# A change to a kernel

A Trainium2 kernel in raw Bass. Each change is traced through the code before it is run; then its result is given, and at the end why.

## The inputs

From the reference program:

~~~python
D_MODEL = 1024
BATCH = 1
SEQ = 2048
DEPTH = 1
D_MIX = D_MODEL
HEAD_DIM = 64
W_A = D_MIX // 4
W_B = D_MIX // 4
W_C = D_MIX - W_A - W_B
N_HEADS_A = W_A // HEAD_DIM
N_Q_HEADS = W_C // HEAD_DIM
GQA_GROUP = 4
N_KV_HEADS = N_Q_HEADS // GQA_GROUP
KV_W = N_KV_HEADS * HEAD_DIM
CHUNK = 128
CONV_WIDTH = 31
CONV_PAD = CONV_WIDTH // 2
WINDOW = 128
BLOCK = 128
N_BUCKETS = 32
MAX_DISTANCE = 128
LN_EPS = 1e-5
NEG_INF = -1e30
DEEPNORM_ALPHA = (2 * DEPTH) ** 0.25
DEEPNORM_BETA = (8 * DEPTH) ** -0.25
SPLITS = (W_A, W_A, W_A,
          W_B, W_B, W_B,
          W_C, KV_W, KV_W, W_C)
D_IN = 3 * W_A + 3 * W_B + 2 * W_C + 2 * KV_W
ATTN_WIDTH = 3 * D_MODEL // 4
N_ATTN_HEADS = ATTN_WIDTH // HEAD_DIM
CONV_WIDTH_2 = D_MODEL - ATTN_WIDTH
MIX_WIDTH = ATTN_WIDTH + CONV_WIDTH_2
IN_WIDTH = 4 * ATTN_WIDTH + 4 * CONV_WIDTH_2
CONV_K = 3
DILATED_PATTERNS = ((128, 1), (512, 4), (2048, 16))
ROPE_THETA = 10000.0
NORM_EPS = 1e-6
_drawn_inputs = setup_inputs
def setup_inputs(seed=0):
    out = dict(first_inputs(seed))
    for name, value in second_inputs(seed + 1).items():
        if name != "x":
            out[name + "_2"] = value
    return out
def setup_inputs(seed=0):
    import zlib
    import numpy as np
    out = dict(_drawn_inputs(seed))
    spreads = {}
    factors = {'gmlp_ln_g': 7.308,
     'gmlp_ln_b': 8.0,
     'b_spatial': 3.601,
     'conv_b': 8.0,
     'conv_ln_g': 6.17,
     'conv_ln_b': 8.0,
     'attn_sink': 64.0,
     'rel_bias': 3.238,
     'norm_pre_g_2': 3.735,
     'norm_post_g_2': 46.444}
    for name, (base, spread) in spreads.items():
        noise = np.random.default_rng([zlib.crc32(name.encode()), seed]).standard_normal(out[name].shape)
        drawn = base * np.exp(spread * noise) if base else spread * noise
        out[name] = __import__('jax').numpy.asarray(drawn.astype(out[name].dtype))
    for name, factor in factors.items():
        out[name] = (out[name] * factor).astype(out[name].dtype)
    return out
~~~

## The kernel

This version passes the check below. Parts that the changes do not touch are left out, as marked.

~~~python
import itertools
import concourse.bass as bass
from concourse import mybir
F32 = mybir.dt.float32
FR = mybir.dt.float32r
FH = mybir.dt.float16
BF = mybir.dt.bfloat16
ALU = mybir.AluOpType
ACT = mybir.ActivationFunctionType
S, D = 2048, 1024
NT = S // 128
NEG = -1e30
LN_EPS = 1e-5
# ... lines 14 to 19 stand in the diff
class Sem:
    def __init__(self, h):
        self.h, self.n, self.base = h, 0, 0
    def up(self, by=1):
        self.n += by
        return self.h, by
    def at(self, k):
        return self, (self.base + k if k > 0 else 0)
    def now(self):
        return self, self.n
# ... lines 30 to 32 left out
    def wait_ge(self, sem, value):
        if self.seen.get(sem, 0) < value:
            self.seen[sem] = value
            self.e.wait_ge(sem.h, value)
def two_block_program(nc, A, out, ctx, stack):
    pe, act, dve, pool, sp = (Engine(e) for e in (nc.tensor, nc.scalar, nc.vector, nc.gpsimd, nc.sync))
# ... lines 39 to 42 left out
    def sem(name):
        if name not in named:
            kind = kind_of(name)
            old = spare.get(kind)
            named[name] = old.pop() if old else Sem(ctx.enter_context(nc.semaphore(f"{name}_{next(serial)}")))
            named[name].base = named[name].n
        return named[name]
    def sems(name, n):
        return [sem(f"{name}{i}") for i in range(n)]
# ... lines 52 to 66 left out
    def scratch(name, shape, dt=F32):
        return nc.dram_tensor("scr_" + name, shape, dt, kind="Internal").ap()
    def f(ap):
        return ap.bitcast(F32)
    def sb(name, shape, dt=F32, scope=ctx):
        return scope.enter_context(nc.sbuf_tensor(name, shape, dt))
    def sbs(name, n, shape, dt=F32, scope=ctx):
        return [sb(f"{name}{i}", shape, dt, scope) for i in range(n)]
    banks = [ctx.enter_context(nc.psum_tensor(f"bank{i}", [128, 512], F32)) for i in range(8)]
    bank_free = [(sem("p_mm"), 0)] * 8
    class Banks:
        def __init__(self, ids):
            self.ids, self.n = ids, 0
        def take(self, freed):
            b = self.ids[self.n % len(self.ids)]
            self.n += 1
            before, bank_free[b] = bank_free[b], freed
            return banks[b], before
    ident = sb("ident", [128, 128])
    sink = sb("sink", [128, 8])
    gT = sb("gT", [128, 8])
    bT = sb("bT", [128, 8])
    g2T = sb("g2T", [128, 8])
# ... lines 90 to 92 left out
    cw2 = sb("cw2", [128, 2, 3])
# ... lines 94 to 97 left out
    FIRST, REST = (c_first, 48), (c_rest, 128)
    POWER = (g_set, 1)
    def sp_first_constants():
        for dst, src in ((ident[:], A["c_ident"]), (gT[:], A["ln_in_g"].rearrange("(t p) -> p t", p=128)),
                         (bT[:], A["ln_in_b"].rearrange("(t p) -> p t", p=128))):
            nc.sync.dma_start(dst, src, allow_slow_non_contiguous=True).then_inc(*c_first.up(16))
    def sp_other_constants():
        pairs = [(sink[:], A["attn_sink"].partition_broadcast(128).rearrange("p a h -> p (a h)")),
                 (g2T[:], A["norm_pre_g_2"].rearrange("(t p) -> p t", p=128)),
                 (bs[:], A["b_spatial"][0].rearrange("h i -> i h")),
                 (cb[:], A["conv_b"][0].rearrange("(c p) -> p c", p=128))]
# ... lines 109 to 111 left out
        for dst, src in pairs:
# ... lines 113 to 115 left out
        ins = None
# ... lines 117 to 186 left out
    def norm_stage(tag, scope, src, gain, shift, gain_ready, x_ready, late, xh, xl, keep, wts, outs, heads, ones):
# ... lines 188 to 199 left out
        vr = sbs(f"{tag}vr", 2, [128, 512], F32, scope)
# ... lines 201 to 205 left out
        work = [("load", 0)]
# ... lines 207 to 219 left out
        for item in work:
# ... lines 221 to 235 left out
        def sp_fetch(g):
            for t in range(4):
# ... lines 238 to 245 stand in the diff
                dve.wait_ge(*x_in[t].at(16 * (g + 1)))
# ... lines 247 to 250 left out
                dve.wait_ge(*d_st.now())
# ... lines 252 to 413 left out
        d_z, d_cg, d_tap, d_si, d_ug, d_row = sem("d_z"), sem("d_cg"), sem("d_tap"), sem("d_si"), sem("d_ug"), sem("d_row")
        fbuf, tbuf = sbs("s1s", 3, [128, 512], F32, scope), sbs("s1st", 2, [128, 512], F32, scope)
        ain, acc = sb("ain", [128, S + 30], scope=scope), sb("acc", [128, S], scope=scope)
# ... lines 417 to 419 left out
        work, taps, n_bias, n_conv, n_ug = [], [], 0, -1, -1
# ... lines 421 to 444 left out
        for at, item in enumerate(work):
# ... lines 446 to 616 left out
        d_si, d_st, d_nm, d_ws, d_vl, d_sp, d_cb = (sem("d_" + n) for n in ("si", "st", "nm", "ws", "vl", "sp", "cb"))
# ... lines 618 to 624 left out
        rows = {n: sb("row" + n, [128, 256], scope=scope) for n in ("ag", "ab", "cg", "cb")}
        work, open_ = [], [["ws", 0, 0]]
# ... lines 627 to 656 left out
        for at, item in enumerate(work):
# ... lines 658 to 750 left out
                    nc.vector.scalar_tensor_tensor(fbuf[i % 2][:], tbuf[t][:], 1.0, plan["bank", 1, i][0][:], ALU.add, ALU.mult).then_inc(*d_si.up())
# ... lines 752 to 867 left out
        kT = [sb(f"kT{n}", [128, S], FR, scope) for n in ("A", "B", "l")]
# ... lines 869 to 872 left out
        sm, pr = sbs("sm", 3, [128, 384], F32, scope), sbs("pr", 5, [128, 384], F32, scope)
        pth, ptl = sbs("pth", 4, [128, 384], FH, scope), sbs("ptl", 4, [128, 384], FH, scope)
        mx = sbs("mx", 3, [128, 5, 8], F32, scope)
        wo = OutWeights("wo", scope, A["w_out"][0], 128, 1, wo_hi, wo_lo)
        q_in, g_in, k_in, b_in, v_in = sems("q", 2), sems("cg", 3), sems("k1", 4), sems("b1", 4), sems("v1", 4)
        p_s, p_pt, p_o = sem("p_s"), sem("p_pt"), sem("p_o")
        a_ph, a_ex, a_sk = sem("a_ph"), sem("a_ex"), sem("a_sk")
        d_mx, d_pl, d_nm, d_y, d_ns = sem("d_mx"), sem("d_pl"), sem("d_nm"), sem("d_y"), sem("d_ns")
        g_y, g_w = sem("g_y"), sem("g_w")
        wo.split_by(g_w, 2)
        N = 8 * NT
        units = []
        sbk, tbk, obk = Banks([0, 1, 2, 3]), Banks([4, 5]), Banks([6, 7])
# ... lines 886 to 1052 left out
    def project_stage(scope, Y, wo):
# ... lines 1054 to 1057 left out
        xr = sbs("xr", 5, [128, D], F32, scope)
        st, mv, rs = sb("stP", [128, 5, 12], scope=scope), sb("mvP", [128, 5, 2], scope=scope), sb("rsP", [128, 5], scope=scope)
        y_in, x_in, x_out, c_in, x_last = sems("yin", 3), sems("xr", 5), sems("xo", 5), sem("ld0"), sem("x1last")
        p_tr, p_mm = sem("p_tr"), sem("p_mm")
        a_yh = sem("a_yh")
        d_yl, d_rs, d_z, d_st, d_fn = sem("d_yl"), sem("d_rs"), sem("d_z"), sem("d_st"), sem("d_fn")
        g_bc, g_rs, g_pw, g_fn = sem("g_bc"), sem("g_rs"), sem("g_pw"), sem("g_fn")
        tbk, mbk = Banks([0, 1, 2, 3]), Banks([4, 5, 6, 7])
        t_bank, m_bank = {}, {}
        for n in range(NT):
# ... lines 1068 to 1073 stand in the diff
                pe.wait_ge(*before)
                pe.wait_ge(*y_in[n % 3].at(16 * (n // 3 + 1)))
                for c in range(4):
                    src = yin[n % 3][:, 128 * c:128 * c + 128] if h == 0 else Y[:, n, 128 * c:128 * c + 128]
                    ins = nc.tensor.transpose(bank[:, 128 * c:128 * c + 128], src, ident[:])
                ins.then_inc(*p_tr.up())
        def pe_program():
            pe_turn(0)
            for n in range(NT):
# ... lines 1083 to 1086 left out
                for h in range(2):
# ... lines 1088 to 1091 left out
                    products(bank[:], lambda c: (yh[:, c, :], yl[:, c, :]), lambda c: (wo.hi[:, c, cs], wo.lo[:, c, cs]), 8).then_inc(*p_mm.up())
        def act_program():
            for n in range(NT):
                for h in range(2):
                    act.wait_ge(*p_tr.at(2 * n + h + 1))
# ... lines 1097 to 1103 stand in the diff
        def dve_turn(n):
# ... lines 1105 to 1170 left out
        def sp_program():
# ... lines 1172 to 1175 left out
            sp_fetch(2)
# ... lines 1177 to 1183 stand in the diff
        pool_program()
# ... lines 1185 to 1191 stand in the diff
        p_mm, a_q, a_qh, d_rp, d_ql = sem("p_mm"), sem("a_q"), sem("a_qh"), sem("d_rp"), sem("d_ql")
        hbuf, lbuf = sbs("s2sh", 2, [128, 512], FR, scope), sbs("s2sl", 2, [128, 512], FR, scope)
        cosT, sinT = sb("cosT", [128, S], scope=scope), sb("sinT", [128, S], scope=scope)
        qf, qr = sbs("qf", 3, [128, 512], F32, scope), sbs("qr", 2, [128, 512], F32, scope)
        bk, tiles = Banks(range(8)), []
        for n in range(6):
            dst, r0, scale = ((q2h, q2l), 256 * n, -0.125) if n < 3 else ((k2h, k2l), 256 * (n - 3), 1.0)
# ... lines 1199 to 1203 left out
        N = len(tiles)
# ... lines 1205 to 1220 left out
        def act_split(m):
            act.wait_ge(*d_rp.at(3 * m + 3))
            act.wait_ge(*h_out[m % 2].at(16 * (m // 2)))
            act.wait_ge(*d_ql.at(m - 1))
            nc.scalar.activation(hbuf[m % 2][:], qf[m % 3][:], ACT.Copy).then_inc(*a_qh.up())
# ... lines 1226 to 1242 stand in the diff
        def sp_store(m):
            x = tiles[m]
            dh, dl = (d[x["r"]:x["r"] + 128, x["c"]:x["c"] + 512] for d in x["dst"])
            sp.wait_ge(*a_qh.at(m + 1))
            nc.sync.dma_start(dh, f(hbuf[m % 2][:])).then_inc(*h_out[m % 2].up(16))
# ... lines 1248 to 1268 left out
    def gate_stage(scope, wts, first, xh, xl):
        begin()
        s_out, h_out, l_out = sems("sf", 3), sems("sh", 2), sems("sl", 2)
        p_mm = sem("p_mm")
        a_hc, a_t, a_bh = sem("a_hc"), sem("a_t"), sem("a_bh")
# ... lines 1274 to 1280 stand in the diff
        for n, (what, c) in enumerate(kinds):
# ... lines 1282 to 1295 left out
        def pe_program():
            for x in tiles:
# ... lines 1298 to 1300 left out
                pe_dense(x["kind"], x["step"], x["g"], first + x["n"], wts, xh, xl, bank).then_inc(*p_mm.up())
        def act_program():
# ... lines 1303 to 1312 stand in the diff
                    nc.scalar.activation(tbuf[x["t"]][:], bank[:], ACT.Tanh, scale=0.5).then_inc(*a_t.up())
                    if what == "bt":
# ... lines 1315 to 1317 left out
                        nc.scalar.activation(hbuf[(k - 1) % 2][:], tbuf[x["t"]][:], ACT.Copy).then_inc(*a_bh.up())
        def dve_program():
            for x in tiles:
                bank, what, k, c = x["bank"][0], x["what"], x["k"], x["c"]
# ... lines 1322 to 1341 stand in the diff
                    nc.vector.tensor_tensor(acc[:, s:s + 512], bank[:], acc[:, s:s + 512], ALU.mult).then_inc(*d_bg.up())
                elif what == "bt":
                    tb, hb, lb = tbuf[x["t"]], hbuf[(k - 1) % 2], lbuf[(k - 1) % 2]
                    dve.wait_ge(*a_t.at(x["tk"]))
                    nc.vector.scalar_tensor_tensor(tb[:], tb[:], 1.0, bank[:], ALU.add, ALU.mult).then_inc(*d_bs.up())
# ... lines 1347 to 1378 left out
        pe_program()
# ... lines 1380 to 1402 stand in the diff
            nb = NT // d
            for g in range(16):
# ... lines 1405 to 1410 stand in the diff
            t = len(mixes)
            mixes.append(dict(j=j, q=quarter, final=final, by=by, t=t))
            mixing.append([t, [None] * delay + ["A"] + [None] * (3 if j < 5 else 0) + list("BCDEFG")])
        def mix_on(most, list_):
            for entry in mixing[:most]:
                part_ = entry[1].pop(0)
                if part_:
                    list_.append(("mix", entry[0], part_))
                if part_ == "G":
                    mixed[mixes[entry[0]]["j"], mixes[entry[0]]["q"]] = entry[0]
                if not entry[1]:
                    mixing.remove(entry)
        pair_parts, loading = [], []
        work += [("pair", 0, 4, k) for k in range(10)] + [("values", 0)] + [("pair", 0, 4, k) for k in range(10, 40)]
        def step(s):
# ... lines 1426 to 1431 left out
            if 0 <= s - 4 < N:
                work.append(("rest", s - 4))
            if 0 <= s - 6 < N:
# ... lines 1435 to 1457 stand in the diff
        def fetch_on(s_):
            while (5, s_ // 4) not in mixed:
                mix_on(2, later)
# ... lines 1461 to 1464 left out
        for n in range(NT):
# ... lines 1466 to 1469 left out
            if n + 2 < NT:
                fetch_on(n + 2)
            later.append(("project", n))
# ... lines 1473 to 1479 stand in the diff
        OPS = {"B": 3, "D": 5, "F": 4, "G": 6}
# ... lines 1481 to 1491 stand in the diff
                x = units[item[1]]
                if x["g"] % 2 == 0:
                    on_act = x["d"] < 16 and x["g"] % 4 == 2
                    n_row[not on_act] += 1
                    o_bank = obk.take(a_row.at(n_row[0]) if on_act else d_row.at(n_row[1]))
# ... lines 1497 to 1503 stand in the diff
                if part_ == "A":
                    m["slot"], m["k"] = len(mix_order) % 2, len(mix_order)
# ... lines 1506 to 1509 left out
                if part_ in OPS:
                    mix_n[m["by"]] += OPS[part_]
                    after[item[1], part_] = (g_mix if m["by"] == "pool" else d_mix).at(mix_n[m["by"]])
                if part_ == "G":
# ... lines 1514 to 1530 stand in the diff
            src = [kept[m["j"] % 2][:, 4 * m["q"]:4 * m["q"] + 4, :], c[:, :, 0, :], c[:, :, 1, :]]
            heads = [x[:, :, 0:130].rearrange("p t (h c) -> p t h c", h=2) for x in src]
            return src, heads, ce[k][:, 3], [ce[k][:, n] for n in range(3)], cd[k]
        def mix_ops(eng, e, m, part_, done):
# ... lines 1535 to 1554 left out
            elif part_ == "G":
# ... lines 1556 to 1562 left out
                e.tensor_tensor(V[0], V[0], V[2], ALU.add).then_inc(*done.up())
                gv = gt[m["slot"]][:].rearrange("p t (h c) -> p t h c", h=2)
                eng.wait_ge(*done.now())
                eng.wait_ge(*g_in[m["slot"]].at(16 * (m["k"] // 2 + 1)))
                e.tensor_tensor(gv, V[0], gv, ALU.mult).then_inc(*done.up())
        def mix_dst(m):
            return y2[512 * m["q"]:512 * m["q"] + 512, 128 * m["j"]:128 * m["j"] + 128].rearrange("(t p) c -> p t c", p=128)
        def pe_unit(item):
# ... lines 1571 to 1590 stand in the diff
                w, p = x["w"], pr[u % 4]
                bank, before = x["t"]
                pe.wait_ge(*before)
                pe.wait_ge(*a_ex.at(2 * u + 2))
                for hh in range(2):
                    for c in range(x["nk"]):
                        ins = nc.tensor.transpose(bank[:, w * hh + 128 * c:w * hh + 128 * c + 128], p[:, hh, 128 * c:128 * c + 128], ident[:])
# ... lines 1598 to 1617 left out
        def act_unit(item):
# ... lines 1619 to 1636 left out
            elif item[0] == "mix" and item[2] == "C":
                m = mixes[item[1]]
                act.wait_ge(*after[item[1], "B"])
                nc.scalar.activation(ce[m["slot"]][:, 0:3], ce[m["slot"]][:, 0:3], ACT.Exp).then_inc(*a_mix.up())
        def dve_unit(item):
            if item[0] == "scores":
                u, x = item[1], units[item[1]]
                w, row = x["w"], row_of(x)
# ... lines 1645 to 1653 stand in the diff
                w = 2 * x["w"]
                dve.wait_ge(*a_ph.at(u + 1))
                nc.vector.scalar_tensor_tensor(ptl[u % 3][:, 0:w], x["t"][0][:, 0:w], PSCALE, pth[u % 3][:, 0:w], ALU.mult, ALU.subtract).then_inc(*d_pl.up())
# ... lines 1657 to 1662 left out
            elif item[0] == "mix":
                m, part_ = mixes[item[1]], item[2]
                src, _, M, _, _ = mix_views(m)
                if part_ == "B":
# ... lines 1667 to 1673 left out
                    dve.wait_ge(*d_min.now())
                    nc.vector.tensor_tensor(M, M, src[2][:, :, 130:132], ALU.min).then_inc(*d_min.up())
                elif part_ == "E":
                    dve.wait_ge(*after[item[1], "D"])
                    nc.vector.reciprocal(M, M).then_inc(*d_rec.up())
# ... lines 1679 to 1685 stand in the diff
                    if item[2] == "G":
                        pool.wait_ge(*after[item[1], "G"])
                        nc.gpsimd.dma_start(mix_dst(m), gt[m["slot"]][:]).then_inc(*yp[m["slot"]].up(16))
        def sp_unit(item):
            if item[0] == "pair":
                _, j, parts, k = item
                c, hh, part_ = k // 10, k % 10 // 5, k % 5
                cols = slice(S // parts * c, S // parts * c + S // parts)
                done = q0_in[c] if parts > 1 else qk_in[j % 2]
                rows, own, buf = slice(128 * j + 64 * hh, 128 * j + 64 * hh + 64), slice(64 * hh, 64 * hh + 64), qk[j % 2]
                half = slice(64 * (part_ // 2), 64 * (part_ // 2) + 64)
# ... lines 1697 to 1703 stand in the diff
                    nc.sync.dma_start(f(buf[2 + hh][half, cols]), k2h[rows, cols]).then_inc(*done.up(16))
# ... lines 1705 to 1742 stand in the diff
            elif item[0] == "mix" and item[2] == "G" and mixes[item[1]]["by"] == "dve":
# ... lines 1744 to 1755 stand in the diff
        wait_all(hand_over([g_mix, *yp, *cm_in, *g_in]))
        scope.__exit__(None, None, None)
        with stack() as sc:
# ... lines 1759 to 1762 left out
            xr, ybuf = sbs("x2r", 3, [128, D], F32, sc), sbs("yo", 3, [128, D], F32, sc)
# ... lines 1764 to 1852 left out
            def sp_out(item):
                if item[0] == "fetch":
# ... lines 1855 to 1861 left out
                    for dst, src in zip(yt[n % 3], (c2h, c2l)):
                        nc.sync.dma_start(f(dst[:, 6:8, :]), src[:, rows].rearrange("(c p) s -> p c s", p=128)).then_inc(*t_in[n % 3].up(16))
                    sp.wait_ge(*g_y2.at(n - 2))
                    nc.sync.dma_start(xr[n % 3][:], x1[rows, :]).then_inc(*x_in[n % 3].up(16))
                elif item[0] == "split" and item[1] + 2 < wp.n:
                    wp.sp_load(item[1] + 2)
# ... lines 1868 to 1874 stand in the diff
                sp_out(item)
# ... lines 1876 to 1895 left out
    x1 = scratch("x1", [S, D])
    toep, biasd = scratch("toep", [8, 512]), scratch("biasd", [128, 8, 384])
    q2h, q2l = scratch("q2h", [768, S]), scratch("q2l", [768, S])
    k2h, k2l = scratch("k2h", [768, S]), scratch("k2l", [768, S])
# ... lines 1900 to 1906 stand in the diff
    AU, AV, AG, BA, BB, BG, CQ, CK, CV, CG = 0, 256, 512, 768, 1024, 1280, 1536, 2048, 2176, 2304
# ... lines 1908 to 1918 left out
    def queries(p0):
        def dst(i):
            r, c = 128 * (p0 + i // 4), 512 * (i % 4)
            return qh[r:r + 128, c:c + 512], ql[r:r + 128, c:c + 512]
        return dst
    with stack() as sc:
# ... lines 1925 to 1931 stand in the diff
            wait_all(hand_over())
        with stack() as s2:
            spatial_stage(s2, wts, 9, xh, xl)
            wait_all(hand_over())
    with stack() as s1:
        Y = sb("Y", [128, NT, 512], scope=s1)
        wo_hi, wo_lo = (sb("wo" + n, [128, 8, D], FR, s1) for n in "hl")
        with stack() as sc:
# ... lines 1940 to 1946 stand in the diff
    chunks2 += [chunk("f", [(H2, 128), (C2, 128)]), chunk("f", [(B2, 128), (GC2, 128)]), chunk("n", [(G2, 256)]),
                chunk("f", [(H2 + 128, 128), (C2 + 128, 128)]), chunk("f", [(B2 + 128, 128), (GC2 + 128, 128)]),
                chunk("n", [(G2 + 256, 256)]), chunk("n", [(G2 + 512, 256)])]
    def values(c):
        return lambda i: v23[256 * i:256 * i + 256, 4 * VW * c:4 * VW * c + 4 * VW].rearrange("(u p) c -> p u c", p=128)
    with stack() as sc:
# ... lines 1953 to 1959 stand in the diff
            wait_all(hand_over())
        with stack() as s2:
# ... lines 1962 to 2002 left out
~~~

## The check

Each version is built for the chip and then run in the instruction-level simulator with its race detector on. The run must end, and the outputs must be finite and agree with the reference within bounds. A version can fail by a data race, a semaphore race, a deadlock, NaN or inf, wrong values, a read of memory that it has not written, or a refusal by the build. The simulator fills memory that was never written with NaN and refuses most reads of bytes that still belong to an earlier tile.

## Change 1, to the kernel above

~~~diff
--- before.py
+++ after.py
@@ -14,6 +14,7 @@
 RMS_EPS = 1e-6
 DEEPNORM = 2 ** 0.25
 PATTERNS = (1, 4, 16)
+STRIPES = {1: 16, 4: 4, 16: 1}
 PSCALE = 1024.0
 VW = 194
 PW = 132
@@ -238,8 +239,9 @@
                 r = (4 * g + t) * 128
                 if g > 0:
                     sp.wait_ge(*p_tr.at(8 * g))
-                elif x_ready is not None:
-                    sp.wait_ge(*x_ready[t])
+                elif t == 0:
+                    for token in x_ready:
+                        sp.wait_ge(*token)
                 nc.sync.dma_start(xs[t][:], src[r:r + 128, :]).then_inc(*x_in[t].up(16))
         def dve_scale(g):
             for t in range(4):
@@ -1068,6 +1070,8 @@
             for h in range(2):
                 t_bank[n, h] = tbk.take(d_yl.at(2 * n + h + 1))
                 m_bank[n, h] = mbk.take(d_z.at(2 * n + h + 1))
+        def x1_rows(n):
+            return x1.rearrange("(r t l) c -> t l r c", r=16, t=NT)[n]
         def pe_turn(n):
             for h in range(2):
                 bank, before = t_bank[n, h]
@@ -1097,7 +1101,7 @@
                     act.wait_ge(*p_mm.at(2 * (n - 2)))
                     nc.scalar.activation(yt[n % 3][0][:, 4 * h:4 * h + 4, :], t_bank[n, h][0][:].rearrange("p (k s) -> p k s", k=4), ACT.Copy).then_inc(*a_yh.up())
             act.wait_ge(*d_fn.at(NT + 2))
-            nc.scalar.dma_start(x1[128 * (NT - 1):S, :], xr[(NT - 1) % 5][:]).then_inc(*x_last.up(16))
+            nc.scalar.dma_start(x1_rows(NT - 1), xr[(NT - 1) % 5][:]).then_inc(*x_last.up(16))
         def dve_residual(n):
             dve.wait_ge(*x_in[n % 5].at(16 * (n // 5 + 1)))
             nc.vector.tensor_scalar(xr[n % 5][:], xr[n % 5][:], mu_in[:, n:n + 1], rs_in[:, n:n + 1], ALU.subtract, ALU.mult).then_inc(*d_rs.up())
@@ -1177,7 +1181,7 @@
             for n in range(NT):
                 if n > 0:
                     sp.wait_ge(*g_fn.at(2 * n))
-                    nc.sync.dma_start(x1[128 * (n - 1):128 * n, :], xr[(n - 1) % 5][:]).then_inc(*x_out[(n - 1) % 5].up(16))
+                    nc.sync.dma_start(x1_rows(n - 1), xr[(n - 1) % 5][:]).then_inc(*x_out[(n - 1) % 5].up(16))
                 if n + 3 < NT:
                     sp_fetch(n + 3)
         sp_program()
@@ -1185,7 +1189,7 @@
         dve_program()
         act_program()
         pe_program()
-        return [(x_out[t], x_out[t].base + 16) for t in range(4)]
+        return [s.now() for s in (*x_out, x_last)]
     def rope_stage(scope, wts, first, xh, xl):
         begin()
         h_out, l_out, r_in, c_in = sems("sh", 2), sems("sl", 2), sems("qr", 2), sem("ld0")
@@ -1226,17 +1230,18 @@
         def dve_program():
             for m in range(N):
                 x = tiles[m]
-                c, q, r = x["c"], qf[m % 3], qr[m % 2]
+                q, r = (b[:].rearrange("p (r l) -> p r l", r=4) for b in (qf[m % 3], qr[m % 2]))
+                cos, sin = (b[:].rearrange("p (l r) -> p r l", r=16)[:, 4 * x["g"]:4 * x["g"] + 4, :] for b in (cosT, sinT))
                 dve.wait_ge(*a_q.at(m + 1))
                 dve.wait_ge(*r_in[m % 2].at(64 * (m // 2 + 1)))
                 dve.wait_ge(*c_in.at(32))
-                nc.vector.tensor_tensor(q[:], q[:], cosT[:, c:c + 512], ALU.mult).then_inc(*d_rp.up())
-                nc.vector.tensor_tensor(r[:], r[:], sinT[:, c:c + 512], ALU.mult).then_inc(*d_rp.up())
+                nc.vector.tensor_tensor(q, q, cos, ALU.mult).then_inc(*d_rp.up())
+                nc.vector.tensor_tensor(r, r, sin, ALU.mult).then_inc(*d_rp.up())
                 dve.wait_ge(*d_rp.now())
-                nc.vector.tensor_tensor(q[:], q[:], r[:], ALU.add).then_inc(*d_rp.up())
+                nc.vector.tensor_tensor(q, q, r, ALU.add).then_inc(*d_rp.up())
                 dve.wait_ge(*a_qh.at(m + 1))
                 dve.wait_ge(*l_out[m % 2].at(16 * (m // 2)))
-                nc.vector.scalar_tensor_tensor(lbuf[m % 2][:], q[:], 1.0, f(hbuf[m % 2][:]), ALU.mult, ALU.subtract).then_inc(*d_ql.up())
+                nc.vector.scalar_tensor_tensor(lbuf[m % 2][:], qf[m % 3][:], 1.0, f(hbuf[m % 2][:]), ALU.mult, ALU.subtract).then_inc(*d_ql.up())
         def pool_program():
             for n in range(6):
                 wts.pool_split(first + n + 1)
@@ -1274,7 +1279,8 @@
         d_z, d_hc, d_cv, d_bg, d_bs, d_bl, d_si = (sem("d_" + n) for n in ("z", "hc", "cv", "bg", "bs", "bl", "si"))
         fbuf, tbuf = sbs("s3s", 3, [128, 512], F32, scope), sbs("s3st", 2, [128, 512], F32, scope)
         hbuf, lbuf = sbs("s3sh", 2, [128, 512], FR, scope), sbs("s3sl", 2, [128, 512], FR, scope)
-        uin, acc = sb("uin", [128, S + 2], scope=scope), sb("acc2", [128, S], scope=scope)
+        uin, acc = sb("uin", [128, 18, 128], scope=scope), sb("acc2", [128, S], scope=scope)
+        taps = uin[:].rearrange("p r l -> p (r l)")
         kinds = (("hc", 0), ("bg", 0), ("gate", 0), ("hc", 1), ("bg", 1), ("gate", 1), ("gate", 2))
         bk, tiles, t_n, t_free = Banks(range(8)), [], 0, [(p_mm, 0)] * 2
         count = dict.fromkeys(("ha", "hd", "ba", "bt", "gate"), 0)
@@ -1303,10 +1309,10 @@
             for x in tiles:
                 bank, what, k = x["bank"][0], x["what"], x["k"]
                 if what == "ha":
-                    s = 2 + 512 * (x["i"] % 4)
+                    i4 = 4 * (x["i"] % 4)
                     act.wait_ge(*p_mm.at(x["mm"]))
                     act.wait_ge(*d_cv.at(3 * x["c"]))
-                    nc.scalar.activation(uin[:, s:s + 512], bank[:], ACT.Copy).then_inc(*a_hc.up())
+                    nc.scalar.activation(uin[:, 2 + i4:6 + i4, :], bank[:].rearrange("p (r l) -> p r l", r=4), ACT.Copy).then_inc(*a_hc.up())
                 elif what in ("bt", "gate"):
                     act.wait_ge(*p_mm.at(x["mm"]))
                     act.wait_ge(*x["t_before"])
@@ -1322,20 +1328,24 @@
                 s = 512 * (x["i"] % 4)
                 if what == "ha" and x["i"] == 0:
                     dve.wait_ge(*d_cv.at(3 * c))
-                    nc.vector.memset(uin[:, 0:2], 0.0).then_inc(*d_z.up())
+                    nc.vector.memset(uin[:, 0:2, 0:1], 0.0).then_inc(*d_z.up())
                 elif what == "hd":
                     dve.wait_ge(*p_mm.at(x["mm"]))
                     dve.wait_ge(*a_hc.at(k))
-                    nc.vector.tensor_tensor(uin[:, 2 + s:514 + s], bank[:], uin[:, 2 + s:514 + s], ALU.mult).then_inc(*d_hc.up())
+                    i4 = 4 * (x["i"] % 4)
+                    own = uin[:, 2 + i4:6 + i4, :]
+                    nc.vector.tensor_tensor(own, bank[:].rearrange("p (r l) -> p r l", r=4), own, ALU.mult).then_inc(*d_hc.up())
                     if x["i"] == 7:
                         dve.wait_ge(*d_hc.now())
                         dve.wait_ge(*d_z.now())
+                        nc.vector.tensor_copy(uin[:, 0:2, 1:128], uin[:, 16:18, 0:127]).then_inc(*d_z.up())
+                        dve.wait_ge(*d_z.now())
                         dve.wait_ge(*REST)
                         dve.wait_ge(*d_bl.at(4 * c))
-                        nc.vector.tensor_scalar(acc[:], uin[:, 0:S], cw2[:, c, 0:1], None, ALU.mult).then_inc(*d_cv.up())
+                        nc.vector.tensor_scalar(acc[:], taps[:, 0:S], cw2[:, c, 0:1], None, ALU.mult).then_inc(*d_cv.up())
                         for m in range(1, 3):
                             dve.wait_ge(*d_cv.now())
-                            nc.vector.scalar_tensor_tensor(acc[:], uin[:, m:m + S], cw2[:, c, m:m + 1], acc[:], ALU.mult, ALU.add).then_inc(*d_cv.up())
+                            nc.vector.scalar_tensor_tensor(acc[:], taps[:, 128 * m:128 * m + S], cw2[:, c, m:m + 1], acc[:], ALU.mult, ALU.add).then_inc(*d_cv.up())
                 elif what == "ba":
                     dve.wait_ge(*p_mm.at(x["mm"]))
                     dve.wait_ge(*d_cv.at(3 * c + 3))
@@ -1380,23 +1390,25 @@
     def dilated_stage(late_scope, out_dst):
         begin()
         kept = sbs("kept", 2, [128, NT, PW], F32, late_scope)
+        part_rows = sbs("prow", 2, [128, NT, PW], F32, late_scope)
         cm, gt = sbs("cm", 2, [128, 4, 2, PW], F32, late_scope), sbs("gt", 2, [128, 4, 128], F32, late_scope)
         ce, cd = sbs("ce", 2, [128, 4, 4, 2], F32, late_scope), sbs("cd", 2, [128, 4, 4, 2], F32, late_scope)
         wp = OutWeights("wp", late_scope, A["w_out_2"], 256, 2, None, None)
         scope = stack().__enter__()
-        qk = [[sb(f"qk{n}{i}", [128, S], FR, scope) for n in ("qA", "qB", "kA", "kB", "lA", "lB")] for i in range(2)]
+        qk = [[sb(f"qk{n}{i}", [128, S], FR, scope) for n in ("qA", "qB", "kA", "kB", "l")] for i in range(2)]
+        qd = [sbs(f"qd{i}", 2, [128, 4, 128], FR, scope) for i in range(3)]
         vr = sbs("v2", 2, [128, 16, 2 * VW], BF, scope)
-        ob = sbs("ob", 4, [128, 4, PW], F32, scope)
         sm, pr = sbs("s2m", 3, [128, 2, 256], F32, scope), sbs("p2r", 4, [128, 2, 256], F32, scope)
         pth, ptl = sbs("p2h", 3, [128, 512], FH, scope), sbs("p2l", 3, [128, 512], FH, scope)
-        mask2 = sb("mask2", [128, 256], scope=scope)
-        m_in, qk_in, q0_in, v_in, o_out = sem("ld0"), sems("qk", 2), sems("qk0", 4), sems("v2", 2), sems("ob", 4)
+        mask = {d: sb(f"mask{d}", [128, 256], scope=scope) for d in PATTERNS}
+        m_in, qk_in, q0_in, v_in, o_out = sem("ld0"), sems("qk", 2), sems("qk0", 4), sems("v2", 2), sems("ob", 2)
         cm_in, g_in, yp, yo = sems("cm", 2), sems("gt", 2), sems("yp", 2), sems("yo", 2)
         p_s, p_pt, p_o = sem("p_s"), sem("p_pt"), sem("p_o")
         a_ph, a_ex, a_row, a_mix = sem("a_ph"), sem("a_ex"), sem("a_row"), sem("a_mix")
-        d_mx, d_pl, d_row, d_min, d_rec, d_mix = (sem("d_" + n) for n in ("mx", "pl", "row", "min", "rec", "mix"))
-        g_zero, g_mix = sem("g_zero"), sem("g_mix")
-        pairs = [(j, d) for j in range(6) for d in (PATTERNS if j < 5 else PATTERNS[::-1])]
+        d_mx, d_pl, d_row, d_min, d_rec, d_mix, d_mask = (sem("d_" + n) for n in ("mx", "pl", "row", "min", "rec", "mix", "mask"))
+        g_q, g_mix = sem("g_q"), sem("g_mix")
+        ORDER = PATTERNS[::-1]
+        pairs = [(j, d) for j in range(6) for d in (ORDER if j < 5 else ORDER[::-1])]
         N = 16 * len(pairs)
         units = []
         for n, (j, d) in enumerate(pairs):
@@ -1405,6 +1417,10 @@
                 r, b = g // nb, g % nb
                 nk = 2 if b else 1
                 units.append(dict(n=n, j=j, d=d, g=g, r=r, b=b, nk=nk, w=128 * nk, v0=r * nb + b - nk + 1))
+        fours = [u for u in range(0, N, 4) if units[u]["d"] < 16]
+        for n, u in enumerate(fours):
+            for x in units[u:u + 4]:
+                x["of4"] = n
         work, later, mixing, n_mix = [], [], [], 0
         mixes, mixed = [], {}
         def mix(j, quarter, final, delay, by, list_):
@@ -1435,23 +1451,25 @@
                 work.append(("gather", s - 6))
                 x = units[s - 6]
                 j, d, g = x["j"], x["d"], x["g"]
-                if g == 15 and d == 16 and j < 5:
+                if g == 15 and d == 1 and j < 5:
                     for quarter in range(4):
                         mix(j, quarter, quarter == 3, 9 * quarter, "pool", work)
-                if j == 5 and d == 1 and g % 4 == 3:
+                if j == 5 and d == 16 and g % 4 == 3:
                     mix(j, g // 4, False, 0, "pool" if g == 3 else "dve", work)
         for s in range(N):
             n, g = s // 16, s % 16
             j, d = pairs[n]
             step(s)
-            mix_on(2 if (j, d) == (5, 1) else 4, work)
+            mix_on(2 if (j, d) == (5, 16) else 4, work)
             if g == 6 and n + 1 < len(pairs):
                 work.append(("values", n + 1))
-            if g == 7 and d == 1:
+            if s % 2 == 0 and s - s % 4 + 8 in fours:
+                work.append(("reorder", s - s % 4 + 8, s % 4 // 2))
+            if g == 7 and d == 16:
                 loading = [("pair", j + 1, 1, k) for k in range(10)] if j + 1 < 6 else []
             if (j, d, g) == (5, 4, 0):
                 work += [("weights", 0), ("weights", 1)]
-            if (g + 16 * PATTERNS.index(d) if d < 16 else 0) >= 8 and g % 2 == 0 and loading:
+            if (g + 16 * ORDER.index(d) if d > 1 else 0) >= 8 and g % 2 == 0 and loading:
                 work.append(loading.pop(0))
         for s in range(N, N + 6):
             step(s)
@@ -1473,7 +1491,10 @@
             mix_on(2, later)
             mix_on(2, later)
         later.append(("finish", NT - 1))
-        sbk, tbk, obk = Banks([0, 1, 2, 3]), Banks([4, 5]), Banks([6, 7])
+        tbk, obk = Banks([4, 5]), Banks([6, 7])
+        s_before = bank_free[0:4]
+        bank_free[0:4] = [d_mx.at(2 * N)] * 4
+        ob_n, ob_free, parts_at = [0, 0], [], {}
         n_ob, n_row, row_at, o_bank, values_at, v_n = 0, [0, 0], {}, None, {}, [0, 0]
         after, mix_n, stored, y_n = {}, {"pool": 0, "dve": 0}, {}, {"pool": [0, 0], "dve": [0, 0]}
         mix_order, min_n, act_n = {}, 0, 0
@@ -1481,11 +1502,16 @@
         for item in work + later:
             if item[0] == "scores":
                 x = units[item[1]]
-                x["s"] = sbk.take(d_mx.at(2 * item[1] + 2))
-                if x["d"] > 1:
-                    if x["g"] % 4 == 0:
-                        n_ob += 1
+                u = item[1]
+                x["s"] = [banks[u // 2 % 2 * 2 + hh][:, 256 * (u % 2):256 * (u % 2) + x["w"]] for hh in range(2)]
+                x["s_before"] = s_before if u < 4 else [d_mx.at(2 * (u - 4) + 2)]
+                if x["d"] < 16:
+                    n_ob += x["g"] == 0
                     x["ob"] = n_ob - 1
+                    if x["g"] == 0:
+                        ob_free.append(o_out[x["ob"] % 2].at(ob_n[x["ob"] % 2]))
+                        ob_n[x["ob"] % 2] += 16 * STRIPES[x["d"]]
+                        parts_at.setdefault(x["j"], []).append(o_out[x["ob"] % 2].at(ob_n[x["ob"] % 2]))
             elif item[0] == "turn":
                 units[item[1]]["t"] = tbk.take(d_pl.at(item[1] + 1))
             elif item[0] == "gather":
@@ -1497,7 +1523,7 @@
                 x["o"], x["row_by"], x["rows"] = o_bank, on_act, (a_row.at(n_row[0]), d_row.at(n_row[1]))
             elif item[0] == "values":
                 n = item[1]
-                v_n[n % 2] += 16 * (4 if pairs[n][1] == 4 else 1)
+                v_n[n % 2] += 16 * STRIPES[pairs[n][1]]
                 values_at[n] = v_in[n % 2].at(v_n[n % 2])
             elif item[0] == "mix":
                 m, part_ = mixes[item[1]], item[2]
@@ -1514,17 +1540,22 @@
                     y_n[m["by"]][m["slot"]] += 16
                     stored[item[1]] = (yp if m["by"] == "pool" else yo)[m["slot"]].at(y_n[m["by"]][m["slot"]])
         mix_of = {(m["j"], m["q"]): m["t"] for m in mixes}
+        def blocks(x, d):
+            return x.rearrange("p (r t l) -> p t r l", t=NT, l=8 * d)
+        def stripes(x, d):
+            return x.rearrange("(r t l) c -> r l t c", t=NT, l=8 * d)
         def before_row(x):
-            if x["d"] == 1:
+            if x["d"] == 16:
                 return after[mix_of[x["j"] - 2, 3], "G"] if x["j"] >= 2 else d_mx.at(0)
-            return o_out[x["ob"] % 4].at(16 * (x["ob"] // 4))
+            return ob_free[x["ob"]]
+        def out_of(x):
+            return kept[x["j"] % 2] if x["d"] == 16 else part_rows[x["ob"] % 2]
         def row_of(x):
-            return kept[x["j"] % 2][:, x["g"], :] if x["d"] == 1 else ob[x["ob"] % 4][:, x["g"] % 4, :]
+            return out_of(x)[:, x["g"], :]
         def rows_of(x):
-            g = x["g"]
-            return kept[x["j"] % 2][:, g - 1:g + 1, 0:130] if x["d"] == 1 else ob[x["ob"] % 4][:, g % 4 - 1:g % 4 + 1, 0:130]
+            return out_of(x)[:, x["g"] - 1:x["g"] + 1, 0:130]
         def own_rows(m):
-            n = next(n for n, p in enumerate(pairs) if p == (m["j"], 1))
+            n = next(n for n, p in enumerate(pairs) if p == (m["j"], 16))
             return 16 * n + (15 if m["j"] < 5 else 4 * m["q"] + 3)
         def mix_views(m):
             c, k = cm[m["slot"]], m["slot"]
@@ -1571,20 +1602,22 @@
             if item[0] == "scores":
                 u, x = item[1], units[item[1]]
                 j, d, w, buf = x["j"], x["d"], x["w"], qk[x["j"] % 2]
-                bank, before = x["s"]
                 if j == 0:
-                    for c in range(x["g"] // 4 + 1 if d == 1 else 4):
+                    for c in range(x["g"] // 4 + 1 if d == 16 else 4):
                         pe.wait_ge(*q0_in[c].at(160))
                 else:
                     pe.wait_ge(*qk_in[j % 2].at(160 * ((j + 1) // 2)))
-                pe.wait_ge(*g_zero.at(4))
-                pe.wait_ge(*before)
-                q0, k0 = x["r"] + d * 128 * x["b"], x["r"] + d * 128 * (x["b"] - x["nk"] + 1)
-                qc, kc = slice(q0, q0 + d * 127 + 1, d), slice(k0, k0 + d * (w - 1) + 1, d)
+                if d < 16:
+                    pe.wait_ge(*g_q.at(2 * (x["of4"] + 1)))
+                for before in x["s_before"]:
+                    pe.wait_ge(*before)
+                g, k0 = x["g"], x["g"] - x["nk"] + 1
                 for hh in range(2):
-                    dst = bank[:, 256 * hh:256 * hh + w]
-                    nc.tensor.matmul(dst, buf[hh][:, qc], buf[2 + hh][:, kc], start=True, stop=False)
-                    ins = nc.tensor.matmul(dst, buf[hh][:, qc], buf[4 + hh][:, kc], start=False, stop=True)
+                    dst = x["s"][hh].rearrange("p (t r l) -> p t r l", t=x["nk"], l=8 * d)
+                    q = buf[hh][:, 128 * g:128 * g + 128] if d == 16 else qd[x["of4"] % 3][hh][:, g % 4, :]
+                    own = slice(64 * hh, 64 * hh + 64)
+                    nc.tensor.matmul(dst, q, blocks(buf[2 + hh][:], d)[:, k0:g + 1], start=True, stop=False)
+                    ins = nc.tensor.matmul(dst, q[own], blocks(buf[4][:], d)[own, k0:g + 1], start=False, stop=True)
                 ins.then_inc(*p_s.up())
             elif item[0] == "turn":
                 u, x = item[1], units[item[1]]
@@ -1645,9 +1678,9 @@
                 dve.wait_ge(*p_s.at(u + 1))
                 dve.wait_ge(*a_ex.at(2 * (u - 2)))
                 dve.wait_ge(*before_row(x))
-                dve.wait_ge(*m_in.at(16))
+                dve.wait_ge(*d_mask.at(2))
                 for hh in range(2):
-                    nc.vector.tensor_tensor_reduce(sm[u % 3][:, hh, 0:w], x["s"][0][:, 256 * hh:256 * hh + w], mask2[:, 256 - w:256], 1.0, -NEG,
+                    nc.vector.tensor_tensor_reduce(sm[u % 3][:, hh, 0:w], x["s"][hh], mask[x["d"]][:, 256 - w:256], 1.0, -NEG,
                                                    ALU.add, ALU.min, row[:, 130 + hh:131 + hh]).then_inc(*d_mx.up())
             elif item[0] == "rest":
                 u, x = item[1], units[item[1]]
@@ -1679,7 +1712,16 @@
                 if m["by"] == "dve" and part_ in OPS:
                     mix_ops(dve, nc.vector, m, part_, d_mix)
         def pool_unit(item):
-            if item[0] == "mix":
+            if item[0] == "reorder":
+                _, u, hh = item
+                x = units[u]
+                j, d, g, n = x["j"], x["d"], x["g"], x["of4"]
+                if n >= 3:
+                    pool.wait_ge(*p_s.at(fours[n - 3] + 4))
+                for token in [q.at(160) for q in q0_in] if j == 0 else [qk_in[j % 2].at(160 * ((j + 1) // 2))]:
+                    pool.wait_ge(*token)
+                nc.gpsimd.tensor_copy(qd[n % 3][hh][:].rearrange("p t (r l) -> p t r l", l=8 * d), blocks(qk[j % 2][hh][:], d)[:, g:g + 4]).then_inc(*g_q.up())
+            elif item[0] == "mix":
                 m = mixes[item[1]]
                 if m["by"] == "pool" and item[2] in OPS:
                     mix_ops(pool, nc.gpsimd, m, item[2], g_mix)
@@ -1697,7 +1739,7 @@
                 if j >= 2:
                     sp.wait_ge(*p_s.at(48 * (j - 1)))
                 if part_ == 4:
-                    nc.sync.dma_start(f(buf[4 + hh][own, cols]), k2l[rows, cols]).then_inc(*done.up(16))
+                    nc.sync.dma_start(f(buf[4][own, cols]), k2l[rows, cols]).then_inc(*done.up(16))
                 elif part_ % 2 == 0:
                     nc.sync.dma_start(f(buf[hh][half, cols]), (q2h, q2l)[hh ^ (part_ // 2)][rows, cols]).then_inc(*done.up(16))
                 else:
@@ -1705,38 +1747,32 @@
             elif item[0] == "values":
                 n = item[1]
                 j, d = pairs[n]
-                nb, c = NT // d, 2 * VW * j
+                c = 2 * VW * j
                 if n >= 2:
                     sp.wait_ge(*p_o.at(16 * (n - 1)))
-                if d == 16:
-                    nc.sync.dma_start(vr[n % 2][:], v23.rearrange("(p r) c -> p r c", r=16)[:, :, c:c + 2 * VW]).then_inc(*v_in[n % 2].up(16))
-                else:
-                    view = v23.rearrange("(b p r) c -> r p b c", p=128, r=d)
-                    for r in range(d):
-                        nc.sync.dma_start(vr[n % 2][:, r * nb:r * nb + nb, :], view[r][:, :, c:c + 2 * VW]).then_inc(*v_in[n % 2].up(16))
+                for r in range(STRIPES[d]):
+                    nc.sync.dma_start(vr[n % 2][8 * d * r:8 * d * r + 8 * d, :, :], stripes(v23[:, c:c + 2 * VW], d)[r]).then_inc(*v_in[n % 2].up(16))
             elif item[0] == "weights":
                 wp.sp_load(item[1])
             elif item[0] == "gather":
                 u, x = item[1], units[item[1]]
                 j, d, g = x["j"], x["d"], x["g"]
-                if g % 4 == 3 and d > 1:
-                    p = part[PATTERNS.index(d) - 1][j]
-                    dst = (p.rearrange("(b p r) c -> r p b c", p=128, r=4)[g // 4] if d == 4 else
-                           p.rearrange("(p r) c -> p r c", r=16)[:, g - 3:g + 1, :])
+                if g == 15 and d < 16:
                     for token in x["rows"]:
                         sp.wait_ge(*token)
                     sp.wait_ge(*d_mx.at(2 * u + 2))
-                    nc.sync.dma_start(dst, ob[x["ob"] % 4][:]).then_inc(*o_out[x["ob"] % 4].up(16))
+                    for r in range(STRIPES[d]):
+                        nc.sync.dma_start(stripes(part[d][j], d)[r], out_of(x)[8 * d * r:8 * d * r + 8 * d, :, :]).then_inc(*o_out[x["ob"] % 2].up(16))
             elif item[0] == "mix" and item[2] == "A":
                 m = mixes[item[1]]
                 j, q, k, slot = m["j"], m["q"], m["k"], m["slot"]
                 rows = slice(512 * q, 512 * q + 512)
-                for i in range(4):
-                    sp.wait_ge(*o_out[i].at(16 * (2 * j + 2)))
+                for token in parts_at[j]:
+                    sp.wait_ge(*token)
                 if k >= 2:
                     sp.wait_ge(*after[mix_order[k - 2], "G"])
-                for n in range(2):
-                    nc.sync.dma_start(cm[slot][:, :, n, :], part[n][j][rows, :].rearrange("(t p) c -> p t c", p=128)).then_inc(*cm_in[slot].up(16))
+                for n, d in enumerate((4, 1)):
+                    nc.sync.dma_start(cm[slot][:, :, n, :], part[d][j][rows, :].rearrange("(t p) c -> p t c", p=128)).then_inc(*cm_in[slot].up(16))
                 if k >= 2:
                     sp.wait_ge(*stored[mix_order[k - 2]])
                 nc.sync.dma_start(gt[slot][:], sg2[rows, 128 * j:128 * j + 128].rearrange("(t p) c -> p t c", p=128)).then_inc(*g_in[slot].up(16))
@@ -1744,12 +1780,14 @@
                 m = mixes[item[1]]
                 sp.wait_ge(*after[item[1], "G"])
                 nc.sync.dma_start(mix_dst(m), gt[m["slot"]][:]).then_inc(*yo[m["slot"]].up(16))
-        def pool_zeros():
-            for buf in qk:
-                for hh in range(2):
-                    nc.gpsimd.memset(f(buf[4 + hh][64 - 64 * hh:128 - 64 * hh, :]), 0.0).then_inc(*g_zero.up())
-        nc.sync.dma_start(mask2[:], A["c_mask2"]).then_inc(*m_in.up(16))
-        pool_zeros()
+        nc.sync.dma_start(mask[16][:], A["c_mask2"]).then_inc(*m_in.up(16))
+        for d in (4, 1):
+            for r in range(STRIPES[d]):
+                nc.sync.dma_start(sm[d // 4][8 * d * r:8 * d * r + 8 * d, 0, :], A["c_mask2"].rearrange("(l r) k -> r l k", r=STRIPES[d])[r]).then_inc(*m_in.up(16))
+        dve.wait_ge(*m_in.at(16 * 21))
+        for d in (4, 1):
+            nc.vector.tensor_copy(mask[d][:].rearrange("p (t r l) -> p t r l", t=2, l=8 * d),
+                                  sm[d // 4][:, 0, :].rearrange("p (t l r) -> p t r l", t=2, l=8 * d)).then_inc(*d_mask.up())
         for program in (sp_unit, pool_unit, dve_unit, act_unit, pe_unit):
             for item in work:
                 program(item)
@@ -1868,7 +1906,7 @@
                 elif item[0] == "finish":
                     n = item[1]
                     sp.wait_ge(*g_y2.at(n + 1))
-                    nc.sync.dma_start(out_dst[128 * n:128 * n + 128, :], ybuf[n % 3][:]).then_inc(*o2_out[n % 3].up(16))
+                    nc.sync.dma_start(out_dst.rearrange("(l r) c -> r l c", r=16)[n], ybuf[n % 3][:]).then_inc(*o2_out[n % 3].up(16))
             nc.sync.dma_start(pg[:], A["norm_post_g_2"].partition_broadcast(128)).then_inc(*pg_in.up(16))
             for item in later:
                 sp_unit(item)
@@ -1900,7 +1938,7 @@
     v23 = scratch("v23", [S, 12 * VW], BF)
     sg2 = scratch("sg2", [S, 768])
     c2h, c2l = scratch("c2h", [256, S]), scratch("c2l", [256, S])
-    part = [[scratch(f"part{i}_{j}", [S, PW]) for j in range(6)] for i in range(2)]
+    part = {d: [scratch(f"part{d}_{j}", [S, PW]) for j in range(6)] for d in (4, 1)}
     y2 = scratch("y2", [S, 768])
     def chunk(kind, cols, fast=False, scale=1.0):
         return dict(kind=kind, cols=cols, fast=fast, scale=scale)
@@ -1925,7 +1963,7 @@
         xh, xl = sb("xh", [128, 8, S], FR, sc), sb("xl", [128, 8, S], FR, sc)
         wts = Weights("w1", sc, A["w_in"][0], chunks1)
         with stack() as s2:
-            norm_stage("a", s2, x, gT, bT, FIRST, None, False, xh, xl, True, wts, (keys_or_values, queries(0), queries(2)), (4, 2), False)
+            norm_stage("a", s2, x, gT, bT, FIRST, (), False, xh, xl, True, wts, (keys_or_values, queries(0), queries(2)), (4, 2), False)
             wait_all(hand_over())
         with stack() as s2:
             conv_stage(s2, wts, 3, xh, xl)
@@ -1940,7 +1978,7 @@
             wo = window_stage(sc, Y, wo_hi, wo_lo)
             wait_all(hand_over())
         with stack() as sc:
-            x1_first = project_stage(sc, Y, wo)
+            x1_done = project_stage(sc, Y, wo)
     Q2, K2, V2, G2, H2, B2, C2, GC2 = 0, 768, 1536, 2304, 3072, 3328, 3584, 3840
     chunks2 = [chunk("n", [(V2 + 256 * c, 256)], True) for c in range(3)]
     chunks2 += [chunk("f", [(at + 256 * c, 256)]) for at in (Q2, K2) for c in range(3)]
@@ -1953,7 +1991,7 @@
         xh, xl = sb("xh2", [128, 8, S], FR, sc), sb("xl2", [128, 8, S], FR, sc)
         wts = Weights("w2", sc, A["w_in_2"], chunks2)
         with stack() as s2:
-            norm_stage("b", s2, x1, g2T, None, REST, x1_first, True, xh, xl, False, wts, [values(c) for c in range(3)], (2, 4), True)
+            norm_stage("b", s2, x1, g2T, None, REST, x1_done, True, xh, xl, False, wts, [values(c) for c in range(3)], (2, 4), True)
             wait_all(hand_over())
         with stack() as s2:
             rope_stage(s2, wts, 3, xh, xl)
~~~

### Trace

1. The hunks in order.
- `STRIPES`: DMAs per pattern.
- `sp_fetch`: at g=0, t=0 waits every token of `x_ready`.
- `project_stage`: stores go through `x1_rows`; returns `now()` of `x_out` and `x_last`.
- `rope_stage`: `cos`, `sin` become strided views.
- `gate_stage`: `uin` [128,18,128], view `taps`, a memset of `uin[:, 0:2, 0:1]`, a copy on `d_z`.
- `dilated_stage`: new `part_rows`, `qd`, `mask`, `d_mask`, `g_q`; `ob`, `g_zero`, `pool_zeros`, `sbk` and one `l` buffer go; `o_out` has 2 semaphores; `ORDER` = (16,4,1).
- `fours`, `reorder` items, swapped roles of d=1 and d=16.
- Score regions in banks 0 to 3, `s_before`, `ob_free`, `parts_at`, `values_at`.
- `blocks`, `stripes`, `before_row`, `out_of`; score matmuls; reduce; pool copy; striped DMAs; mask build; output rows; `part` keyed by d.

2. Row order of `x1`. `"(r t l) c -> t l r c"` with r=16, t=16, l=8 puts partition p = 16l+r of tile n at row 128r+8n+l. Token s = 128n+16l+r, so row i = 128(s%16) + s//16. The output view `"(l r) c -> r l c"`[n] sends row l of tile n to token 16l+n, the inverse. `cos` as `p (l r) -> p r l`, r in 4g..4g+3, gives token 16l+r for column 128r+l. `x["g"]` is set in omitted lines 1199 to 1203; gate tiles use that key as the column group. The maps agree.

3. Readiness of `x1`. The return runs after all programs are emitted, so `now()` covers all 16 stores, and sp waits on them before the first load. Stage "a" passes `()`, an empty loop.

4. Convolution. `uin[:, 2+r, l]` holds token 16l+r. Row 0 needs token 16l-2 = r 14 of l-1 = `uin[16, l-1]`, which the copy `uin[:, 0:2, 1:128] <- uin[:, 16:18, 0:127]` supplies; column 0 is the memset. Tap m reads row r+m, token 16l+r+m-2, as before. Source and destination are disjoint. The copy follows `d_hc.now()` and `d_z.now()`, and the taps follow a second `d_z.now()`. For c=1 the memset waits `d_cv.at(3)`, which also covers the old taps' reads of rows 0, 1. No absolute `d_z` count is printed.

5. Blocks. Row index (r,t,l) with l of 8d. For d=4: r<4, i = 512r+32t+l, r16 = 4r + t//4, l' = 32(t%4)+l, token = 16l' + 4r + t//4. Residue is t//4 = g//nb, block t%4 = b, position 4l+r. The mask rows load `"(l r) k -> r l k"`, r=4, so partition 32r+l gets position 4l+r; the copy permutes columns the same way. For d=1: position 16l+r at partition 8r+l. `stripes` places values and part rows identically. For d=16, nb=1, nk=1, block g is contiguous. The `dst` view has shape (nk, 16/d, 8d), matching the key view.

6. Mask semaphores. 1+4+16 = 21 DMAs, wait 16·21 = 336, all of them. The copies read `sm[1][:,0,:]` and `sm[0][:,0,:]`, fully written by 4×32 and 16×8 partitions. The first reduce, which overwrites `sm[0]`, waits `d_mask.at(2)`.

7. Reorder count. `fours` has 6×2×4 = 48 entries, first 16. Entry u is copied at s = u-8 (hh 0) and u-6 (hh 1); s=8 and 10 serve u=16. `g_q` after entry n is 2(n+1), the value PE waits. Slot n%3 is rewritten after `p_s.at(fours[n-3]+4)`: n=3 (u=28) waits 20, unit 19, issued at s=20. For n=8 (u=64) it waits 40. Pool reads `qk[j%2]`; the reload for j+2 waits `p_s.at(48(j+1))`, and those scores waited `g_q`. For j=5, units start at 240 with d=1: the reorder comes at s=232. Loading is set at s=199, and pops at g=8,10,12,14 of d=16 (4) and six of d=4, ending at s=218. No wait cycle. For j=1 the reorder at s=56 follows loads ending at s=26.

8. Low keys. `buf[4][own]` is written for both hh, 128 partitions. `q[own]` for hh=0 is `(q2h,q2l)[0]` on half 0, for hh=1 part 2 gives `[1^1]` = q2h on half 1. Both operands start at partition 64hh. `pool_zeros` goes with its only printed wait.

9. Score banks. u=0: banks 0,1, columns 0:128; u=1: banks 0,1, columns 256:384; u=2,3: banks 2,3; u=4: banks 0,1, columns 0:128 again. Do two groups in a bank break the written bits? Groups are sequential: start, stop, then the next start. The Trainium skill, "PSUM — Partial Sum Buffer", states that a first matmul clears bits, not data, so unit 0's scores survive. This closes.

10. Is the bank free of DVE while PE writes it? PE for u=1 waits `q0_in`, and `s_before`, the tokens of the previous stage, already met at u=0. It has no wait on `d_mx`. DVE for u=0 waits `p_s.at(1)`, `a_ex`, `before_row`, `d_mask`, then reads `x["s"][hh]` in banks 0 and 1. Nothing orders the unit-1 matmuls into banks 0,1 against those reads. For u=4, PE waits `d_mx.at(2)`, only unit 0's reduces, while unit 1's reduces read columns 256:384 of the same banks. Middle trip u=100: waits `d_mx.at(194)`, unit 96; unit 97 shares banks 0,1. Last, u=287 shares banks 2,3 with 286, unordered. The same skill page states that a TensorE write and a VectorE read in one bank and quadrant collide even at disjoint columns, and that guards go by bank. All operands span 128 partitions. The old `sbk.take` gave each unit a whole bank. The other PE items in between (`turn`, `gather`) wait on older units: `a_ex.at(2u+2)` for an earlier u; the turn offset is in omitted lines 1426 to 1431, but PE issues the scores of unit 1 without any event that follows unit 0's reduce unless a turn of unit 0 precedes it, and even so the reduce of unit 1 against unit 4 would need the same. `rest` trails by 4 and `gather` by 6, so the pipeline lets PE run ahead. The bank conflict stands.

11. Part buffers. `ob` counts 0..11; slot `ob%2`. `ob_free` waits the full prior count; for j=0, 64 on slot 0 and 256 on slot 1. For j=5, ob 10 is d=1 on slot 0: 320+256 = 576; ob 11: 1280+64 = 1344. Mix A waits both, and the next store on each waits through the DVE row writes, which follow `ob_free`. Values: the increments 16, 64, 256 behind `values_at` match the DMA counts.

12. Space per partition. Removed: two `qk` buffers, 16 KiB, and `ob`, 8448 bytes. Added: `part_rows` 16896, `qd` 12288, two masks 2048. Net growth about 6.3 KiB; the total cannot be formed from the printed lines. Legality: the pool copy touches SBUF only, same partitions, float32r in and out; the 3-dim `x1_rows` destination differs in shape from its [128, D] source, and the builder's handling is not printed.

13. Weighing. The index maps and counts close. The unordered PE write and DVE read of banks 0,1 appear at units 0 and 1, and on every later pair, so the forecast is a PSUM bank conflict reported as a data race. A build refusal for space or DMA shape would come earlier but is not shown by the printed lines.

Verdict before the run: it fails with a data race (chance of passing: 27 in 100).

### Result

The version failed with a data race.

~~~text
PsumBankConflict: PSUM bank conflict (core 0): DVE READ(bank0) and the earlier PE WRITE(bank0) both use PSUM bank 0, partitions 0-31, and nothing orders them: the earlier instruction is PE instruction #11538 and engine DVE is only synchronized with PE instructions through #11537.
Prior Instruction I-25455 :  PE Matmult out=[dt.float32@bank0_set+256:[[512, 128], [1, 128]]] in=[dt.float32r@qkkA0_set+128:[[2048, 128], [1, 128]], dt.float32r@qkqA0_set+128:[[2048, 128], [1, 128]]] start_tensor_calc=True stop_tensor_calc=False tile_size=(128, 128) tile_position=(0, 0) 
Current Instruction I-21537 : DVE TENSOR_TENSOR_REDUCE_ADD_MIN wait:S[d_xl_25]>=359 out=[dt.float32@s2m0_set:[[512, 128], [1, 128]], dt.float32@kept0_set+130:[[2112, 128], [1, 1]]] in=[dt.float32@bank0_set:[[512, 128], [1, 128]], dt.float32@mask16_set+128:[[256, 128], [1, 128]], 1000000000000000000000000000000, 1] isa_opcode=174 verify=True op_name=TENSOR_TENSOR_REDUCE_ADD_MIN rd1_en=True subdim=0 shape=CustomDveShape.TTSS imm2=0.0 row=1 perf_max=0 stateful=False 
~~~

## Trying a fix

Step 10 found this. The Prior Instruction is unit 1's first matmul, PE #11538 into bank0 +256; the Current Instruction is unit 0's reduce of bank0, synchronized through #11537. Separate bank pairs for neighbouring units, each reused after its reduces, keep the two heads' row tiles apart.

~~~diff
--- before.py
+++ after.py
@@ -1504,6 +1504,6 @@
                 x = units[item[1]]
                 u = item[1]
-                x["s"] = [banks[u // 2 % 2 * 2 + hh][:, 256 * (u % 2):256 * (u % 2) + x["w"]] for hh in range(2)]
-                x["s_before"] = s_before if u < 4 else [d_mx.at(2 * (u - 4) + 2)]
+                x["s"] = [banks[u % 2 * 2 + hh][:, 0:x["w"]] for hh in range(2)]
+                x["s_before"] = s_before if u < 2 else [d_mx.at(2 * (u - 2) + 2)]
                 if x["d"] < 16:
                     n_ob += x["g"] == 0
~~~

Even units own banks 0 and 1, odd units banks 2 and 3. Unit u waits for d_mx 2(u - 2) + 2, both reduces of unit u - 2, the last readers of its pair; units 0 and 1 wait for all earlier users. The wait reaches back two units instead of four, but those reduces stand earlier in the work order, so a deadlock is unlikely. A race in the new part_rows or qd traffic, hidden so far, is the main risk. Chance of passing: 82 in 100.

The patched version passed the check.

The run confirms that the patched version has no race left that the check finds, and that the space and the other hunks of the change hold together; it was not run on a chip. The patch cures the fault: every reduce now reads banks that no neighbouring unit's matmuls touch. It gives up the packing of two units into one bank, and PE may run at most two units ahead of the reduces instead of four.

## Why change 1 failed

The rule that decides the case comes from the message and from the Trainium skill, "PSUM — Partial Sum Buffer": a TensorE write and a VectorE read in one bank and quadrant collide even at disjoint columns. The kernel before the change was protected by `sbk.take`, which gave each unit a bank of its own. On a chip an overlap raises `PSUM_COLLISION` and can return wrong reads (not run).

The trace in hindsight. The forecast was right. Step 10 decided it: it named unit 1's matmuls against unit 0's reduce, the reported pair. Its second fault, unit 4 waiting `d_mx.at(2)` while unit 1 may still read, is not settled by the runs: it holds only if no `turn` of unit 1 precedes unit 4's scores, and the left-out lines decide that. It is absent from the patched version, where unit 4 waits `d_mx.at(6)` and no longer shares a bank with unit 1. The result settles step 12's doubts: the build accepted the space and the `x1_rows` destination. Steps 2 (`x["g"]`) and 10 (the `turn` offset) rested on left-out lines; the message shows that nothing orders unit 1's first matmul against unit 0's reduce.

To carry over. When a change packs two matmul outputs into different columns of one PSUM bank, check that every read of the bank is ordered against every matmul into it that touches the same quadrant: either the reader waits for the matmul, or the matmul waits for the reader.
